# A change to a kernel

A Trainium2 kernel in Tile for eight cores. Each change is traced through the code before it is run; then its result is given, and at the end why.

## The inputs

From the reference program:

~~~python
D_MODEL = 1024
BATCH = 1
SEQ = 1024
DEPTH = 1
SSM_GROUP = 16
SSM_WIDTH = D_MODEL // 2
SSM_GROUPS = SSM_WIDTH // SSM_GROUP
SSM_STATE = 64
CONV_WIDTH = D_MODEL
CONV_K = 3
D_FF = 4 * D_MODEL
NORM_EPS = 1e-6
DT_MIN = 1e-3
DT_MAX = 1e-1
SPLIT_SIZES = (SSM_WIDTH, CONV_WIDTH, CONV_WIDTH, CONV_WIDTH, D_MODEL, D_MODEL)
IN_COLS = sum(SPLIT_SIZES)
SPLIT_POINTS = tuple(int(v) for v in np.cumsum(SPLIT_SIZES)[:-1])
kernel_name = "hybrid_s5_shortconv_gated_block"
~~~

The reference program's inputs, by name, type and shape, before any split over the cores:

~~~text
x: bfloat16 [1, 1024, 1024]
norm_mix_g: bfloat16 [1, 1024]
w_in: bfloat16 [1, 1024, 5632]
b_in: bfloat16 [1, 5632]
lam_re: bfloat16 [1, 32, 64]
lam_im: bfloat16 [1, 32, 64]
log_dt: bfloat16 [1, 32]
ssm_b_re: bfloat16 [1, 32, 64, 16]
ssm_b_im: bfloat16 [1, 32, 64, 16]
ssm_c_re: bfloat16 [1, 32, 16, 64]
ssm_c_im: bfloat16 [1, 32, 16, 64]
ssm_d: bfloat16 [1, 512]
w_glu_a: bfloat16 [1, 512, 1024]
w_glu_b: bfloat16 [1, 512, 1024]
conv_w: bfloat16 [1, 3, 1024]
conv_b: bfloat16 [1, 1024]
w_conv_out: bfloat16 [1, 1024, 1024]
w_out: bfloat16 [1, 1024, 1024]
norm_mlp_g: bfloat16 [1, 1024]
w_ff1: bfloat16 [1, 1024, 4096]
w_ff2: bfloat16 [1, 4096, 1024]
norm_final_g: bfloat16 [1024]
~~~

## The kernel

This version passes the check below. Lines that stand in the diff are not repeated here, as marked.

~~~python
import contextlib
import concourse.bass as bass
import concourse.tile as tile
from concourse import mybir
from concourse.libnrt import (
    PhysicalAddress,
    get_dma_mask_from_physical,
    logical_to_physical_core_id,
)
from concourse.masks import make_identity
BF = mybir.dt.bfloat16
F32 = mybir.dt.float32
AF = mybir.ActivationFunctionType
OP = mybir.AluOpType
POOL = mybir.EngineType.Pool
EPS = 1e-6
MAGIC = 12582912.0
TWO_PI = 6.283185307179586
KEEP = {
    "x_own", "cols", "g_fin", "w_ga", "w_gb", "w_co", "w_o", "w_f1", "x_tl", "pairs", "z_mine", "z_all",
    "c_mine", "c_all", "g_mine", "g_all", "xg", "ident", "sqrt_eps", "colt",
}
def input_shard_spec():
    every = ("core_a", "core_b", "hbm")
    return {
        "lam_re": (None, every, None),
        "lam_im": (None, every, None),
        "log_dt": (None, every),
        "ssm_b_re": (None, every, None, None),
        "ssm_b_im": (None, every, None, None),
        "ssm_c_re": (None, every, None, None),
        "ssm_c_im": (None, every, None, None),
        "ssm_d": (None, every),
        "conv_w": (None, None, every),
        "conv_b": (None, every),
        "w_ff1": (None, None, "hbm"),
        "w_ff2": (None, "hbm", None),
    }
def _peer(arm, rank):
    lg = arm.logical - arm.logical % 8 + rank
    phys = logical_to_physical_core_id(lg, arm.node_id_4, trn_type="TRN2")
    pa = PhysicalAddress.from_phys(phys)
    return pa, get_dma_mask_from_physical(arm.pa.phys, phys)
def kernel(tc: tile.TileContext, ins: dict, outs: list) -> None:
    nc = tc.nc
# ... lines 46 to 52 stand in the diff
        contextlib.ExitStack() as early_stack,
    ):
        early = early_stack.enter_context(tc.tile_pool(name="early", bufs=1))
        def T(name, shape, dt=BF):
            return (sb if name in KEEP else early).tile(shape, dt, name=name)
        ident = T("ident", [128, 128])
        make_identity(nc, ident[:])
        pw_exp = T("pw_exp", [128, 4], F32)
# ... lines 61 to 73 stand in the diff
        w_in = T("w_in", [128, 8, 704])
        rows = T("rows", [16, 128])
        rowt = T("rowt", [21, 128])
# ... lines 77 to 85 stand in the diff
            sy.dma_start(out=x_nat[:, t : t + n, :], in_=xsrc[:, t : t + n, :])
        load_x(0)
        for i, nm in enumerate(("lam_re", "lam_im")):
            s.dma_start(
                out=rows[8 + 4 * i : 12 + 4 * i, :].rearrange("g (h n) -> g h n", h=2),
                in_=ins[nm][0].unsqueeze(1).to_broadcast([4, 2, 64]),
            )
        s.dma_start(out=ldt[:], in_=ins["log_dt"][0].partition_broadcast(128))
# ... lines 94 to 103 stand in the diff
        for i, cn in enumerate(("ssm_c_re", "ssm_c_im")):
            sy.dma_start(
# ... lines 106 to 126 stand in the diff
        w_o = T("w_o", [128, 8, 1024])
        w_f1 = T("w_f1", [128, 8, 2048])
        for dst, name in ((w_gb, "w_glu_b"), (w_ga, "w_glu_a")):
            src = ins[name][0].rearrange("(r g a) d -> g r a d", r=8, g=4)
            for gi in range(4):
                sy.dma_start(out=dst[:, gi, :], in_=src[gi])
        for dst, name, n in ((w_co, "w_conv_out", 8), (w_o, "w_out", 8)):
            src = ins[name][0].rearrange("(k p) d -> p k d", p=128)
            for k in range(n):
                sy.dma_start(out=dst[:, k, :], in_=src[:, k, :])
        src = ins["w_ff1"][0].rearrange("(k p) f -> p k f", p=128)
        for q in range(2):
            for k in range(8):
                sy.dma_start(out=w_f1[:, k, 1024 * q : 1024 * q + 1024], in_=src[:, k, 1024 * q : 1024 * q + 1024])
        z_mine = T("z_mine", [128, 4, 128])
        z_all = T("z_all", [128, 4, 128])
        c_mine = T("c_mine", [128, 8, 128])
        c_all = T("c_all", [128, 8, 128])
        g_mine = T("g_mine", [128, 2, 8, 128])
        g_all = T("g_all", [128, 8, 2, 128])
        V0, V1, V2, V3, V4, V5, V6, V7, NK = 0, 9, 18, 26, 34, 42, 50, 51, 52
        kv = T("kv", [128, NK], F32)
        ph = T("ph", [128, NK], F32)
        cidx = T("cidx", [128, 128], F32)
        iota = lambda o, pat, base: g.iota(o, pattern=pat, base=base, channel_multiplier=0, allow_small_or_imprecise_dtypes=True)
        iota(kv[:, 0:18].rearrange("p (a b) -> p a b", a=2), [[0, 2], [1, 9]], 0)
        iota(kv[:, 18:34].rearrange("p (a b) -> p a b", a=2), [[0, 2], [1, 8]], 1)
        iota(kv[:, 34:50].rearrange("p (a b) -> p a b", a=2), [[0, 2], [-1, 8]], 7)
        v.memset(kv[:, 50:52], 1.0)
        iota(cidx[:], [[1, 128]], 0)
        phases = [(0.25, 0.5), (0.5, 0.75), (0.5, 0.25), (0.75, 0.5), (0.25, 0.0), (0.5, 0.25), (0.25, 0.25), (0.0, 0.0)]
        edges = [V0, V1, V2, V3, V4, V5, V6, V7, NK]
        for i, (a, b) in enumerate(phases):
            v.memset(ph[0:64, edges[i] : edges[i + 1]], a)
            v.memset(ph[64:128, edges[i] : edges[i + 1]], b)
        W2PI = 6.28317
        ph2 = T("ph2", [128, 2], F32)
        rb = T("rb", [128, 2], F32)
        v.memset(ph2[:, 0:1], 0.25)
        v.memset(ph2[0:64, 1:2], 0.0)
        v.memset(ph2[64:128, 1:2], 0.5)
        v.tensor_scalar(out=rb[:], in0=ph2[:], scalar1=W2PI, scalar2=None, op0=OP.mult)
        zwin = T("zwin", [128, 4, 240])
        g.memset(zwin[:], 0.0)
        vbuf = T("vbuf", [128, 10, 128])
        v.memset(vbuf[:, 0:2, 0:1], 0.0)
        def PS(tag, shape, dt, bufs):
# ... lines 174 to 180 stand in the diff
        lam_re, lam_im = cols[:, 8:12], cols[:, 12:16]
# ... lines 182 to 207 stand in the diff
        ssq = T("ssq", [128, 8], F32)
        rstd = T("rstd", [128, 8], F32)
        def squares(half):
            t0 = 4 * half
            for t in range(t0, t0 + 4):
                if t % 2 == 0:
                    s.activation(sq[:], x_nat[:, t, :], AF.Square, accum_out=ssq[:, t : t + 1])
                else:
                    v.scalar_tensor_tensor(out=sq2[:], in0=x_nat[:, t, :], scalar=1.0, in1=x_nat[:, t, :], op0=OP.mult, op1=OP.mult, accum_out=ssq[:, t : t + 1])
        def scale(half):
            t0 = 4 * half
            for p in range(2):
                a = slice(t0 + 2 * p, t0 + 2 * p + 2)
                g.tensor_scalar(out=rstd[:, a], in0=ssq[:, a], scalar1=1.0 / 1024, scalar2=EPS, op0=OP.mult, op1=OP.add)
                g.tensor_tensor(out=rstd[:, a], in0=rstd[:, a], in1=pw_exp[:, 0:2], op=OP.pow)
                for t in range(t0 + 2 * p, t0 + 2 * p + 2):
                    v.tensor_scalar(out=x_nat[:, t, :], in0=x_nat[:, t, :], scalar1=rstd[:, t : t + 1], scalar2=None, op0=OP.mult)
# ... lines 225 to 231 stand in the diff
                    s.activation(xT[:, k, t0 : t0 + 4, :], pt[:], AF.Copy, scale=g_mix(k))
                else:
                    v.tensor_scalar(out=xT[:, k, t0 : t0 + 4, :], in0=pt[:], scalar1=g_mix(k), scalar2=None, op0=OP.mult)
        fl = lambda t: t[:].rearrange("p a b c -> p (a b c)")
        fl3 = lambda t: t.rearrange("p a b -> p (a b)")
        dt_t = T("dt_t", [128, 4], F32)
        lrdt = T("lrdt", [128, 4], F32)
        theta = T("theta", [128, 4], F32)
        turns = T("turns", [128, 4], F32)
        f1 = T("f1", [128, 4], F32)
        f8 = T("f8", [128, 4], F32)
        f8r = T("f8r", [128, 4], F32)
        cyc = T("cyc", [128, 4, NK], F32)
        cyr = T("cyr", [128, 4, NK], F32)
        ex = T("ex", [128, 4, NK], F32)
        pwr = T("pwr", [128, 4, NK], F32)
        rho = T("rho", [128, 4], F32)
        base = T("base", [128, 4, 128], F32)
        rot = T("rot", [128, 2, 4, 128], F32)
        decay = T("decay", [128, 4, 128], F32)
        wn = T("wn", [128, 4, 8, 16])
        ca = T("ca", [128, 4, 9, 16])
        cas = T("cas", [128, 4, 8, 16])
        def ssm_angles():
            s.activation(dt_t[:], ldt[:], AF.Exp)
            v.tensor_tensor(out=theta[:], in0=lam_im, in1=dt_t[:], op=OP.mult)
            v.tensor_tensor(out=lrdt[:], in0=lam_re, in1=dt_t[:], op=OP.mult)
            v.tensor_scalar(out=turns[:], in0=theta[:], scalar1=1.0 / TWO_PI, scalar2=MAGIC, op0=OP.mult, op1=OP.add)
            v.tensor_scalar(out=turns[:], in0=turns[:], scalar1=-MAGIC, scalar2=None, op0=OP.add)
            C1, C2 = 6.28125, 0.0019350051879882812
            C3 = TWO_PI - C1 - C2
            red = theta
            for c in (C1, C2, C3):
                v.scalar_tensor_tensor(out=red[:], in0=turns[:], scalar=-c, in1=red[:], op0=OP.mult, op1=OP.add)
            v.tensor_scalar(out=f1[:], in0=red[:], scalar1=1.0 / TWO_PI, scalar2=-0.5, op0=OP.mult, op1=OP.max)
            v.tensor_scalar(out=f1[:], in0=f1[:], scalar1=0.5, scalar2=8.0, op0=OP.min, op1=OP.mult)
            v.tensor_scalar(out=f8r[:], in0=f1[:], scalar1=MAGIC, scalar2=None, op0=OP.add)
            v.tensor_scalar(out=f8r[:], in0=f8r[:], scalar1=-MAGIC, scalar2=None, op0=OP.add)
            v.tensor_sub(f8[:], f1[:], f8r[:])
            v.tensor_scalar(out=f1[:], in0=f1[:], scalar1=0.125, scalar2=None, op0=OP.mult)
            bc = lambda t: t[:].unsqueeze(2).to_broadcast([128, 4, NK])
            kb = lambda t: t[:].unsqueeze(1).to_broadcast([128, 4, NK])
            v.tensor_tensor(out=cyc[:], in0=bc(f1), in1=kb(kv), op=OP.mult)
            v.tensor_tensor(out=ex[:], in0=bc(lrdt), in1=kb(kv), op=OP.mult)
            v.tensor_tensor(out=cyc[:], in0=cyc[:], in1=kb(ph), op=OP.add)
            v.tensor_scalar(out=cyr[:], in0=cyc[:], scalar1=MAGIC, scalar2=None, op0=OP.add)
            v.scalar_tensor_tensor(out=cyc[:], in0=cyr[:], scalar=-MAGIC, in1=cyc[:], op0=OP.add, op1=OP.subtract)
            s.activation(ex[:], ex[:], AF.Exp)
            s.activation(rho[:], lrdt[:], AF.Exp, scale=8.0)
            fb = f8[:].unsqueeze(2).to_broadcast([128, 4, 128])
            cb = cidx[:].unsqueeze(1).to_broadcast([128, 4, 128])
            g.tensor_tensor(out=base[:], in0=fb, in1=cb, op=OP.mult)
# ... lines 284 to 290 stand in the diff
            g.tensor_copy(decay[:], rho[:].unsqueeze(2).to_broadcast([128, 4, 128]))
            g.memset(decay[:, :, 0:1], 0.0)
        def ssm_matrices():
            er = T("er", [128, 4, 2], F32)
            q = T("q", [128, 4, 2], F32)
            q2 = T("q2", [128, 4, 2], F32)
            den = T("den", [128, 4], F32)
            dn2 = T("dn2", [128, 4], F32)
            v.tensor_tensor(out=den[:], in0=lam_re, in1=lam_re, op=OP.mult)
            v.tensor_tensor(out=dn2[:], in0=lam_im, in1=lam_im, op=OP.mult)
            v.tensor_tensor(out=den[:], in0=den[:], in1=dn2[:], op=OP.add)
            v.reciprocal(den[:], den[:])
            v.tensor_scalar(out=pwr[:, :, V6 : V6 + 1], in0=pwr[:, :, V6 : V6 + 1], scalar1=-1.0, scalar2=None, op0=OP.add)
            v.tensor_tensor(out=er[:], in0=pwr[:, :, V6 : V6 + 2], in1=den[:].unsqueeze(2).to_broadcast([128, 4, 2]), op=OP.mult)
            v.tensor_tensor(out=q[:], in0=er[:], in1=lam_re.unsqueeze(2).to_broadcast([128, 4, 2]), op=OP.mult)
            v.tensor_tensor(out=q2[:], in0=er[:], in1=lam_im.unsqueeze(2).to_broadcast([128, 4, 2]), op=OP.mult)
            v.tensor_tensor(out=q[:, :, 0], in0=q[:, :, 0], in1=q2[:, :, 1], op=OP.add)
            v.tensor_tensor(out=q[:, :, 1], in0=q[:, :, 1], in1=q2[:, :, 0], op=OP.subtract)
            bb = T("bb", [128, 2, 4, 16], F32)
            bt = T("bt", [128, 2, 4, 16], F32)
            qb = lambda i: q[:, :, i].unsqueeze(1).unsqueeze(3).to_broadcast([128, 2, 4, 16])
            v.tensor_tensor(out=bb[:], in0=ynat[:], in1=qb(0), op=OP.mult)
            v.tensor_tensor(out=bt[:], in0=ynat[:], in1=qb(1), op=OP.mult)
            v.tensor_tensor(out=bb[:, 0], in0=bb[:, 0], in1=bt[:, 1], op=OP.subtract)
            v.tensor_tensor(out=bb[:, 1], in0=bb[:, 1], in1=bt[:, 0], op=OP.add)
            g.tensor_copy(zwin[0:64, :, 112:128], bb[0:64, 0])
            g.tensor_copy(zwin[64:128, :, 112:128], bb[64:128, 1])
            def cmul(e, out_t, n, x1, x2, v1, v2, name, tag):
                t1 = early.tile([128, 4, n, 16], F32, name=name + "1", tag=tag + "1", bufs=1)
                t2 = early.tile([128, 4, n, 16], F32, name=name + "2", tag=tag + "2", bufs=1)
                for tt, xx, vi in ((t1, x1, v1), (t2, x2, v2)):
                    a = xx.unsqueeze(2).to_broadcast([128, 4, n, 16])
                    b = pwr[:, :, vi : vi + n].unsqueeze(3).to_broadcast([128, 4, n, 16])
                    e.tensor_tensor(out=tt[:], in0=a, in1=b, op=OP.mult)
                e.tensor_tensor(out=fl(out_t), in0=fl(t1), in1=fl(t2), op=OP.add)
# ... lines 326 to 338 stand in the diff
        def gates(half):
            for i in range(2):
                ps = project(half, 448 + 128 * i)
                s.activation(g_mine[:, i, 4 * half : 4 * half + 4, :], ps[:].rearrange("p (t c) -> p t c", t=4), AF.Sigmoid, bias=tcol(11 + i))
        cg = T("cg", [128, 8, 128])
        cb_ = T("cbg", [128, 8, 128])
        def conv_in(half):
            a = slice(4 * half, 4 * half + 4)
            ps = project(half, 64 + 128)
            s.activation(cg[:, a, :], ps[:].rearrange("p (t c) -> p t c", t=4), AF.Identity, bias=tcol(9))
            ps = project(half, 64 + 256)
            v.scalar_tensor_tensor(out=vbuf[:, 2 + 4 * half : 6 + 4 * half, :], in0=ps[:].rearrange("p (t c) -> p t c", t=4), scalar=tcol(10), in1=cg[:, a, :], op0=OP.add, op1=OP.mult)
            ps = project(half, 64)
            s.activation(cb_[:, a, :], ps[:].rearrange("p (t c) -> p t c", t=4), AF.Identity, bias=tcol(8))
        with tc.collective(
            replica_groups=[list(range(8))],
            shared_outs=[z_all[:], c_all[:], g_all[:]],
            sems=3,
        ) as cc:
            s_z, s_c, s_g = cc.sems
            squares(0)
            scale(0)
# ... lines 361 to 410 stand in the diff
                te.matmul(psx[:, gi, :], wTs[:, gi, :], uT[:, gi, :], start=True, stop=True)
            f3 = lambda t: t.rearrange("p a b -> p (a b)")
            v1 = T("v1", [128, 4, 128], F32)
            v2 = T("v2", [128, 4, 128], F32)
            st = T("st", [128, 4, 128], F32)
            v.tensor_tensor(out=f3(v1[:]), in0=f3(psw[:]), in1=f3(rot[:, 0]), op=OP.mult)
            v.tensor_tensor(out=f3(v2[:]), in0=f3(psx[:]), in1=f3(rot[:, 1]), op=OP.mult)
            v.tensor_tensor(out=f3(v1[:]), in0=f3(v1[:]), in1=f3(v2[:]), op=OP.add)
            v.tensor_tensor_scan(out=f3(st[:]), data0=f3(decay[:]), data1=f3(v1[:]), initial=0.0, op0=OP.mult, op1=OP.add)
            p1 = T("p1", [128, 4, 128])
# ... lines 421 to 427 stand in the diff
                te.matmul(psy[:, gi, 1:128], cas[:, gi].rearrange("p k a -> p (k a)"), p2[:, gi, 0:127], start=False, stop=True)
            s.activation(f3(z_mine[:]), f3(psy[:]), AF.Gelu_apprx_tanh)
            inc = cc.remote_dma_broadcast_einops(z_all[:], z_mine[:], remote_sem=s_z, rearrange="R (S a) g c -> S (R a) g c")
            cc.wait_inc(s_z, inc, acquire=[z_all[:]])
            conv_in(0)
            conv_in(1)
            v.tensor_copy(vbuf[:, 0:2, 1:128], vbuf[:, 8:10, 0:127])
            o1 = T("o1", [128, 8, 128], F32)
            o2 = T("o2", [128, 8, 128], F32)
            v.tensor_scalar(out=o1[:], in0=vbuf[:, 0:8, :], scalar1=tcol(13), scalar2=tcol(16), op0=OP.mult, op1=OP.add)
            v.scalar_tensor_tensor(out=o2[:], in0=vbuf[:, 1:9, :], scalar=tcol(14), in1=o1[:], op0=OP.mult, op1=OP.add)
            v.scalar_tensor_tensor(out=o1[:], in0=vbuf[:, 2:10, :], scalar=tcol(15), in1=o2[:], op0=OP.mult, op1=OP.add)
            v.tensor_tensor(out=c_mine[:], in0=o1[:], in1=cb_[:], op=OP.mult)
            inc = cc.remote_dma_broadcast_einops(c_all[:], c_mine[:], remote_sem=s_c, rearrange="R p S c -> S p R c")
            cc.wait_inc(s_c, inc, acquire=[c_all[:]])
            gates(1)
            inc = cc.remote_dma_broadcast_einops(g_all[:], g_mine[:], remote_sem=s_g, rearrange="R p i S c -> S p R i c")
# ... lines 445 to 451 stand in the diff
                for j in range(4):
                    k = 4 * b + j
                    v.tensor_scalar(out=xg[:, k, :], in0=pt[:, j, :], scalar1=g_mlp(k), scalar2=None, op0=OP.mult)
        early_stack.close()
        early = early_stack.enter_context(tc.tile_pool(name="late", bufs=1, reuse_waits="tile"))
        w_f2 = T("w_f2", [128, 16, 1024])
# ... lines 458 to 481 stand in the diff
                        for k in range(4):
                            te.matmul(ps[:, j, :], w[:, k, c0 : c0 + 128], z_all[:, k, :], start=k == 0, stop=k == 3)
                sg = T("sg%d" % b, [128, 4, 128])
                s.activation(f3(sg[:]), f3(psb[:]), AF.Sigmoid)
# ... lines 486 to 503 stand in the diff
                        c0 = 512 * b + 128 * j
                        for k in range(4 * kh, 4 * kh + 4):
                            te.matmul(psos[b][:, j, :], w_o[:, k, c0 : c0 + 128], m_t[:, k, :], start=k == 0 and j == 0, stop=k == 7 and j == 3)
            for b in range(2):
                pso = psos[b]
                for j in range(4):
                    k = 4 * b + j
                    v.scalar_tensor_tensor(out=hg[:, k, :], in0=pso[:, j, :], scalar=g_mlp(k), in1=xg[:, k, :], op0=OP.mult, op1=OP.add)
                s.activation(mo[:, 4 * b : 4 * b + 4, :], pso[:], AF.Copy)
            for arm in tc.SwitchCoreId([POOL], n=256):
# ... lines 514 to 532 stand in the diff
            f_own = T("f_own", [128, 16, 128])
# ... lines 534 to 540 stand in the diff
                            for k in range(4 * kh, 4 * kh + 4):
                                te.matmul(psf[:, j, :], w_f1[:, k, c0 : c0 + 128], src_t[:, k, :], start=k == 0 and j == 0, stop=k == 7 and j == 3)
                    a = slice(4 * b, 4 * b + 4)
                    r = early.tile([128, 4, 128], BF, name="relu", tag="relu", bufs=2)
# ... lines 545 to 593 stand in the diff
~~~

## The check

Each version is built for the chip and then run in the instruction-level simulator with its race detector on. The run must end, and the outputs must be finite and agree with the reference within bounds. A version can fail by a data race, a semaphore race, a deadlock, NaN or inf, wrong values, a read of memory that it has not written, or a refusal by the build. The simulator fills memory that was never written with NaN and refuses most reads of bytes that still belong to an earlier tile. Tile gives a tile its slot at its first write; tiles of one tag take their slots in the order in which the code first writes them, while other ready work may be reordered; a deadlock over slots is found when the kernel is built.

## Change 1, to the kernel above

~~~diff
--- before.py
+++ after.py
@@ -46,7 +46,6 @@
     out = outs[0]
     v, s, g, te, sy = nc.vector, nc.scalar, nc.gpsimd, nc.tensor, nc.sync
     pid = sy.partition_id()
-    pid_g = g.partition_id()
     with (
         tc.tile_pool(name="sb", bufs=1) as sb,
         tc.tile_pool(name="ps", bufs=1, space=bass.MemoryType.PSUM) as pp,
@@ -61,13 +60,14 @@
         warm = T("warm", [128, 512])
         v.memset(warm[:], 0.0)
         v.memset(pw_exp[:], -0.5)
-        psw_ = pp.tile([128, 512], F32, name="mm", tag="mm", bufs=6)
-        for i in range(13):
+        psw_ = pp.tile([128, 512], F32, name="mm", tag="mm", bufs=5)
+        for i in range(21):
             te.matmul(psw_[:], warm[:, 0:128], warm[:], start=True, stop=True)
-        s.activation(warm[:, 0:1], warm[:, 0:1], AF.Exp)
+        preload = T("preload", [128, 1], F32)
+        s.activation(preload[:], pw_exp[:, 0:1], AF.Exp)
+        ones = T("ones", [1, 128])
+        v.memset(ones[:], 1.0)
         pairs = T("pairs", [128, 128], F32)
-        for n in range(2):
-            v.tensor_tensor(out=pairs[:, 64 * n : 64 * n + 64], in0=ident[:, 0:64], in1=ident[:, 64:128], op=OP.add)
         sqrt_eps = T("sqrt_eps", [128, 1], F32)
         v.memset(sqrt_eps[:], EPS)
         x_nat = T("x_nat", [128, 8, 1024])
@@ -77,9 +77,9 @@
         ldt = T("ldt", [128, 4])
         cnat = T("cnat", [64, 2, 2, 64])
         ynat = T("ynat", [128, 2, 4, 16])
-        b_u = T("b_u", [128, 64])
+        b_u = T("b_u", [1, 64])
         x_own = T("x_own", [128, 1, 1024])
-        g_fin = T("g_fin", [128, 512])
+        g_fin = T("g_fin", [128, 256])
         xsrc = ins["x"][0].rearrange("(c t) d -> c t d", t=8)
         wsrc = ins["w_in"][0].rearrange("(k p) f -> p k f", p=128)
         def load_x(t, n=1):
@@ -94,10 +94,9 @@
         load_x(1)
         load_x(2, 2)
         s.dma_start(out=rows[0:8, :], in_=ins["norm_mix_g"][0].rearrange("(k p) -> k p", p=128))
+        load_x(4, 2)
         sy.dma_start(out=w_in[:, :, 448:704], in_=wsrc[:, :, bass.ds(pid * 256 + 3584, 256)])
-        load_x(4, 2)
         load_x(6, 2)
-        sy.dma_start(out=w_in[:, :, 0:64], in_=wsrc[:, :, bass.ds(pid * 64, 64)])
         for i, bn in enumerate(("ssm_b_re", "ssm_b_im")):
             for h in range(2):
                 sy.dma_start(out=ynat[64 * h : 64 * h + 64, i, :, :], in_=ins[bn][0].rearrange("g n c -> n g c"))
@@ -106,21 +105,37 @@
                 out=cnat[:, i, :, :],
                 in_=ins[cn][0].rearrange("g c n -> (g c) n").unsqueeze(1).to_broadcast([64, 2, 64]),
             )
-        sy.dma_start(out=b_u[:], in_=ins["b_in"][0, bass.ds(pid * 64, 64)].partition_broadcast(128))
+        sy.dma_start(out=w_in[:, :, 0:64], in_=wsrc[:, :, bass.ds(pid * 64, 64)])
+        sy.dma_start(out=b_u[:], in_=ins["b_in"][0:1, bass.ds(pid * 64, 64)])
+        sy.dma_start(
+            out=rowt[11:13, :],
+            in_=ins["b_in"][0, 3584:5632].rearrange("(r i p) -> i r p", i=2, p=128)[:, bass.ds(pid, 1), :],
+        )
+        sy.dma_start(
+            out=rowt[17:21, :].rearrange("g (t a) -> g t a", t=8),
+            in_=ins["ssm_d"][0].rearrange("(g a) -> g a", a=16).unsqueeze(1).to_broadcast([4, 8, 16]),
+        )
+        sy.dma_start(
+            out=rowt[8:11, :],
+            in_=ins["b_in"][0, 512:3584].rearrange("(i r p) -> i r p", i=3, p=128)[:, bass.ds(pid, 1), :],
+        )
+        sy.dma_start(out=rowt[0:8, :], in_=ins["norm_mlp_g"][0].rearrange("(k p) -> k p", p=128))
+        sy.dma_start(out=rowt[13:16, :], in_=ins["conv_w"][0])
+        sy.dma_start(out=rowt[16:17, :], in_=ins["conv_b"][:, :])
         for i, base in ((1, 1536), (2, 2560), (0, 512)):
             sy.dma_start(
                 out=w_in[:, :, 64 + 128 * i : 192 + 128 * i],
                 in_=wsrc[:, :, bass.ds(pid * 128 + base, 128)],
             )
         sy.dma_start(out=x_own[:], in_=xsrc[:, bass.ds(pid, 1), :])
-        x_tl = T("x_tl", [128, 2, 512])
-        for n in range(2):
-            a = slice(512 * n, 512 * n + 512)
+        x_tl = T("x_tl", [128, 4, 256])
+        for n in range(4):
+            a = slice(256 * n, 256 * n + 256)
             sy.dma_start(
-                out=x_tl[64 * n : 64 * n + 64, :, :],
-                in_=xsrc[:, bass.ds(pid, 1), a].rearrange("(h q) o d -> q h (o d)", h=2),
+                out=x_tl[32 * n : 32 * n + 32, :, :],
+                in_=xsrc[:, bass.ds(pid, 1), a].rearrange("(b q) o d -> q b (o d)", b=4),
             )
-            sy.dma_start(out=g_fin[64 * n : 64 * n + 64, :], in_=ins["norm_final_g"][a].partition_broadcast(64))
+            sy.dma_start(out=g_fin[32 * n : 32 * n + 32, :], in_=ins["norm_final_g"][a].partition_broadcast(32))
         w_ga = T("w_ga", [128, 4, 1024])
         w_gb = T("w_gb", [128, 4, 1024])
         w_co = T("w_co", [128, 8, 1024])
@@ -174,7 +189,7 @@
             return pp.tile(shape, dt, name=tag, tag=tag, bufs=bufs)
         cols = T("cols", [128, 16], F32)
         colt = T("colt", [128, 21], F32)
-        psr = PS("tp", [128, 16], BF, 2)
+        psr = PS("tp", [128, 16], BF, 3)
         te.transpose(psr[:], rows[:], ident[0:16, 0:16])
         v.tensor_copy(cols[:], psr[:])
         g_mix = lambda k: cols[:, k : k + 1]
@@ -182,26 +197,13 @@
         g_mlp = lambda k: colt[:, k : k + 1]
         tcol = lambda i: colt[:, i : i + 1]
         dcol = colt[:, 17:21]
+        skip = T("skip", [128, 4, 128])
         def tail_params():
-            q = g
-            q.dma_start(
-                out=rowt[11:13, :],
-                in_=ins["b_in"][0, 3584:5632].rearrange("(r i p) -> i r p", i=2, p=128)[:, bass.ds(pid_g, 1), :],
-            )
-            q.dma_start(
-                out=rowt[8:11, :],
-                in_=ins["b_in"][0, 512:3584].rearrange("(i r p) -> i r p", i=3, p=128)[:, bass.ds(pid_g, 1), :],
-            )
-            q.dma_start(
-                out=rowt[17:21, :].rearrange("g (t a) -> g t a", t=8),
-                in_=ins["ssm_d"][0].rearrange("(g a) -> g a", a=16).unsqueeze(1).to_broadcast([4, 8, 16]),
-            )
-            q.dma_start(out=rowt[0:8, :], in_=ins["norm_mlp_g"][0].rearrange("(k p) -> k p", p=128))
-            q.dma_start(out=rowt[13:16, :], in_=ins["conv_w"][0])
-            q.dma_start(out=rowt[16:17, :], in_=ins["conv_b"][:, :])
-            pst = PS("tp", [128, 21], BF, 2)
+            pst = PS("tp", [128, 21], BF, 3)
             te.transpose(pst[:], rowt[:], ident[0:21, 0:21])
             v.tensor_copy(colt[:], pst[:])
+            for gi in range(4):
+                g.tensor_scalar(out=skip[:, gi, :], in0=ident[:], scalar1=dcol[:, gi : gi + 1], scalar2=None, op0=OP.mult)
         xT = T("xT", [128, 8, 8, 128])
         sq = T("sq", [128, 1024])
         sq2 = T("sq2", [128, 1024])
@@ -225,7 +227,7 @@
         def flip(half):
             t0 = 4 * half
             for k in range(8):
-                pt = PS("tp", [128, 4, 128], BF, 2)
+                pt = PS("tp", [128, 4, 128], BF, 3)
                 for j in range(4):
                     te.transpose(pt[:, j, :], x_nat[:, t0 + j, 128 * k : 128 * k + 128], ident[:])
                 if k % 2 == 0:
@@ -284,7 +286,7 @@
             s.activation(cyc[:], cyc[:], AF.Sin, scale=-6.2831845)
             v.tensor_tensor(out=pwr[:], in0=cyc[:], in1=ex[:], op=OP.mult)
             for i in range(2):
-                e = v if i == 0 else v
+                e = g
                 e.tensor_scalar(out=rot[:, i], in0=base[:], scalar1=ph2[:, i : i + 1], scalar2=MAGIC, op0=OP.add, op1=OP.add)
                 e.scalar_tensor_tensor(out=rot[:, i], in0=rot[:, i], scalar=-MAGIC, in1=base[:], op0=OP.add, op1=OP.subtract)
                 s.activation(rot[:, i], rot[:, i], AF.Sin, scale=-W2PI, bias=rb[:, i : i + 1])
@@ -326,13 +328,13 @@
             cmul(v, wn, 8, bb[:, 0], bb[:, 1], V4, V5, "wn", "wn")
             xc = T("xc", [128, 2, 4, 16], F32)
             for i in range(2):
-                pc = PS("tp", [128, 64], BF, 2)
+                pc = PS("tp", [128, 64], BF, 3)
                 te.transpose(pc[:], cnat[:, i].rearrange("p h n -> p (h n)"), ident[0:64, 0:64])
-                v.tensor_copy(xc[:, i].rearrange("p g c -> p (g c)"), pc[:])
+                s.activation(xc[:, i].rearrange("p g c -> p (g c)"), pc[:], AF.Copy)
             cmul(g, ca, 9, xc[:, 0], xc[:, 1], V0, V1, "ca", "ca")
             cmul(g, cas, 8, xc[:, 0], xc[:, 1], V2, V3, "cs", "ca")
         def project(half, col):
-            ps = PS("mm", [128, 512], F32, 6)
+            ps = PS("mm", [128, 512], F32, 5)
             for k in range(8):
                 te.matmul(ps[:], w_in[:, k, col : col + 128], xT[:, k, 4 * half : 4 * half + 4, :], start=k == 0, stop=k == 7)
             return ps
@@ -361,50 +363,51 @@
             flip(0)
             squares(1)
             scale(1)
+            flip(1)
             ssm_angles()
             tail_params()
             gates(0)
-            flip(1)
             ssm_matrices()
-            psu = PS("mm", [128, 8, 64], F32, 6)
+            v.tensor_tensor(out=pairs[:, 0:32], in0=ident[:, 0:32], in1=ident[:, 32:64], op=OP.add)
+            v.tensor_tensor(out=pairs[:, 32:64], in0=ident[:, 64:96], in1=ident[:, 96:128], op=OP.add)
+            v.tensor_tensor(out=pairs[:, 0:32], in0=pairs[:, 0:32], in1=pairs[:, 32:64], op=OP.add)
+            for n in range(1, 4):
+                v.tensor_copy(pairs[:, 32 * n : 32 * n + 32], pairs[:, 0:32])
+            psu = PS("mm", [128, 8, 64], F32, 5)
             for t in range(8):
+                te.matmul(psu[:, t, :], ones[:], b_u[:], start=True, stop=False)
                 for k in range(8):
-                    te.matmul(psu[:, t, :], xT[:, k, t, :], w_in[:, k, 0:64], start=k == 0, stop=k == 7)
+                    te.matmul(psu[:, t, :], xT[:, k, t, :], w_in[:, k, 0:64], start=False, stop=k == 7)
             u_nat = T("u_nat", [128, 4, 8, 16])
-            v.tensor_tensor(
-                out=u_nat[:],
-                in0=psu[:].rearrange("p t (g a) -> p g t a", g=4),
-                in1=b_u[:].rearrange("p (g a) -> p g a", g=4).unsqueeze(2).to_broadcast([128, 4, 8, 16]),
-                op=OP.add,
-            )
-            ptu = PS("tp", [128, 4, 128], BF, 2)
+            s.activation(u_nat[:], psu[:].rearrange("p t (g a) -> p g t a", g=4), AF.Copy)
+            ptu = PS("tp", [128, 4, 128], BF, 3)
             for gi in range(4):
                 te.transpose(ptu[:, gi, :], u_nat[:, gi].rearrange("p t a -> p (t a)"), ident[:])
             uT = T("uT", [128, 4, 128])
             v.tensor_copy(uT[:], ptu[:])
             wT = T("wT", [128, 4, 128])
             wTs = T("wTs", [128, 4, 128])
-            ptw = PS("tp", [128, 4, 128], BF, 2)
+            ptw = PS("tp", [128, 4, 128], BF, 3)
             for gi in range(4):
                 te.transpose(ptw[:, gi, :], wn[:, gi].rearrange("p t a -> p (t a)"), ident[:])
-            v.tensor_copy(wT[:], ptw[:])
-            v.tensor_copy(wTs[:, :, 0:64], ptw[:, :, 64:128])
-            v.tensor_copy(wTs[:, :, 64:128], ptw[:, :, 0:64])
+            s.activation(wT[:], ptw[:], AF.Copy)
+            s.activation(wTs[:, :, 0:64], ptw[:, :, 64:128], AF.Copy)
+            s.activation(wTs[:, :, 64:128], ptw[:, :, 0:64], AF.Copy)
             dl = T("dl", [128, 4, 128])
-            psd = PS("mm", [128, 4, 128], F32, 6)
-            for gi in range(4):
+            psd = PS("mm", [128, 4, 128], F32, 5)
+            for gi in range(4):
+                te.matmul(psd[:, gi, :], ident[:], skip[:, gi, :], start=True, stop=False)
                 for t in range(8):
                     te.matmul(
                         psd[:, gi, 16 * t : 128],
                         zwin[:, gi, 112 - 16 * t : 240 - 16 * t],
                         ca[:, gi, 0 : 8 - t, :].rearrange("p k a -> p (k a)"),
-                        start=t == 0,
+                        start=False,
                         stop=t == 7,
                     )
-            for gi in range(4):
-                v.scalar_tensor_tensor(out=dl[:, gi, :], in0=ident[:], scalar=dcol[:, gi : gi + 1], in1=psd[:, gi, :], op0=OP.mult, op1=OP.add)
-            psw = PS("mm", [128, 4, 128], F32, 6)
-            psx = PS("mm", [128, 4, 128], F32, 6)
+            s.activation(f3(dl[:]), f3(psd[:]), AF.Copy)
+            psw = PS("mm", [128, 4, 128], F32, 5)
+            psx = PS("mm", [128, 4, 128], F32, 5)
             for gi in range(4):
                 te.matmul(psw[:, gi, :], wT[:, gi, :], uT[:, gi, :], start=True, stop=True)
             for gi in range(4):
@@ -421,7 +424,7 @@
             p2 = T("p2", [128, 4, 128])
             v.tensor_tensor(out=f3(p1[:]), in0=f3(st[:]), in1=f3(rot[:, 0]), op=OP.mult)
             v.tensor_tensor(out=f3(p2[:]), in0=f3(st[:]), in1=f3(rot[:, 1]), op=OP.mult)
-            psy = PS("mm", [128, 4, 128], F32, 6)
+            psy = PS("mm", [128, 4, 128], F32, 5)
             for gi in range(4):
                 te.matmul(psy[:, gi, :], dl[:, gi, :], uT[:, gi, :], start=True, stop=False)
                 te.matmul(psy[:, gi, 1:128], ca[:, gi, 1:9, :].rearrange("p k a -> p (k a)"), p1[:, gi, 0:127], start=False, stop=False)
@@ -445,7 +448,7 @@
             cc.wait_inc(s_g, inc, acquire=[g_all[:]])
             xg = T("xg", [128, 8, 128])
             for b in range(2):
-                pt = PS("tp", [128, 4, 128], BF, 2)
+                pt = PS("tp", [128, 4, 128], BF, 3)
                 for j in range(4):
                     k = 4 * b + j
                     te.transpose(pt[:, j, :], x_own[:, 0, 128 * k : 128 * k + 128], ident[:])
@@ -458,24 +461,25 @@
         src = ins["w_ff2"][0].rearrange("(k p) d -> p k d", p=128)
         for k in range(16):
             sy.dma_start(out=w_f2[:, k, :], in_=src[:, k, :])
+        preload2 = T("preload2", [128, 1], F32)
         hg = T("hg", [128, 8, 128])
         hg_p = T("hg_p", [128, 8, 128])
-        part = T("part", [128, 2, 512])
-        part_p = T("part_p", [128, 2, 512])
-        o_fin = T("o_fin", [128, 2, 512])
-        rank0 = T("rank0", [128, 2, 8, 512])
+        part = T("part", [128, 4, 256])
+        part_p = T("part_p", [128, 4, 256])
+        o_fin = T("o_fin", [128, 4, 256])
+        rank0 = T("rank0", [128, 4, 7, 256])
         with tc.collective(
             replica_groups=[list(range(8))],
             shared_outs=[hg_p[:], part_p[:], rank0[:]],
-            sems=4,
+            sems=7,
         ) as cc:
-            s_h, s_p, s_f0, s_f1 = cc.sems
+            s_h, s_p, s_f = cc.sems[0], cc.sems[1:3], cc.sems[3:7]
             m_t = T("m_t", [128, 8, 128])
             ya = T("ya", [128, 8, 128], F32)
             gall = g_all[:].rearrange("p r i c -> p (r i) c")
             for b in range(2):
-                psa = PS("mm", [128, 4, 128], F32, 6)
-                psb = PS("mm", [128, 4, 128], F32, 6)
+                psa = PS("mm", [128, 4, 128], F32, 5)
+                psb = PS("mm", [128, 4, 128], F32, 5)
                 for ps, w in ((psb, w_gb), (psa, w_ga)):
                     for j in range(4):
                         c0 = 512 * b + 128 * j
@@ -486,18 +490,19 @@
                 a = slice(4 * b, 4 * b + 4)
                 v.tensor_tensor(out=sg[:], in0=sg[:], in1=gall[:, a, :], op=OP.mult)
                 v.tensor_tensor(out=ya[:, a, :], in0=sg[:], in1=psa[:], op=OP.mult)
+            s.activation(preload2[:], sg[:, 0, 0:1], AF.Sqrt)
             for b in range(2):
-                psc = PS("mm", [128, 4, 128], F32, 6)
+                psc = PS("mm", [128, 4, 128], F32, 5)
                 for j in range(4):
                     c0 = 512 * b + 128 * j
                     for k in range(8):
                         te.matmul(psc[:, j, :], w_co[:, k, c0 : c0 + 128], c_all[:, k, :], start=k == 0, stop=k == 7)
                 a = slice(4 * b, 4 * b + 4)
-                yb = T("yb%d" % b, [128, 4, 128], F32)
+                yb = early.tile([128, 4, 128], F32, name="yb", tag="yb", bufs=1)
                 v.tensor_tensor(out=yb[:], in0=psc[:], in1=gall[:, 8 + 4 * b : 12 + 4 * b, :], op=OP.mult)
                 v.tensor_tensor(out=m_t[:, a, :], in0=yb[:], in1=ya[:, a, :], op=OP.add)
             mo = T("mo", [128, 8, 128])
-            psos = [PS("mm", [128, 4, 128], F32, 6) for _ in range(2)]
+            psos = [PS("mm", [128, 4, 128], F32, 5) for _ in range(2)]
             for kh in range(2):
                 for b in range(2):
                     for j in range(4):
@@ -514,19 +519,21 @@
                 pa, mask = _peer(arm, (arm.logical % 8) ^ 1)
                 cc.remote_dma(hg_p[:], hg[:], remote_sem=s_h, pid=pa.pnc, routing_id=pa.rid, dma_engine_mask=mask)
                 cc.wait_inc(s_h, mask.bit_count(), acquire=[hg_p[:]])
-            h = T("h", [128, 2, 512], F32)
-            sq = T("sqh", [128, 512])
-            pth = PS("tp", [128, 2, 4, 128], BF, 2)
+            h = T("h", [128, 4, 256], F32)
+            sq = T("sqh", [128, 256])
+            pth = PS("tp", [128, 4, 2, 128], BF, 3)
+            for b in range(4):
+                for j in range(2):
+                    for n in range(4):
+                        te.transpose(pth[32 * n : 32 * n + 32, b, j, :], mo[:, 2 * n + j, 32 * b : 32 * b + 32], ident[:], tile_position=(0, 32 * n))
             for b in range(2):
-                for n in range(2):
-                    for j in range(4):
-                        te.transpose(pth[64 * n : 64 * n + 64, b, j, :], mo[:, 4 * n + j, 64 * b : 64 * b + 64], ident[:])
-            v.tensor_tensor(out=f3(h[:]), in0=pth[:].rearrange("p a b c -> p (a b c)"), in1=f3(x_tl[:]), op=OP.add)
-            ssq_h = T("ssq_h", [128, 2], F32)
-            inv_h = T("inv_h", [128, 2], F32)
-            for b in range(2):
+                a = slice(2 * b, 2 * b + 2)
+                v.tensor_tensor(out=f3(h[:, a]), in0=pth[:, a].rearrange("p a b c -> p (a b c)"), in1=f3(x_tl[:, a]), op=OP.add)
+            ssq_h = T("ssq_h", [128, 4], F32)
+            inv_h = T("inv_h", [128, 4], F32)
+            for b in range(4):
                 s.activation(sq[:], h[:, b], AF.Square, accum_out=ssq_h[:, b : b + 1])
-            psh = PS("tp", [128, 2], F32, 2)
+            psh = PS("tp", [128, 4], F32, 3)
             te.matmul(psh[:], pairs[:], ssq_h[:], start=True, stop=True)
             v.tensor_scalar(out=inv_h[:], in0=psh[:], scalar1=1.0 / 1024, scalar2=EPS, op0=OP.mult, op1=OP.add)
             v.reciprocal(inv_h[:], inv_h[:])
@@ -534,7 +541,7 @@
             f_par = T("f_par", [128, 16, 128])
             for src_t, dst_t, nm in ((hg, f_own, "a"), (hg_p, f_par, "b")):
                 for b in range(4):
-                    psf = PS("mm", [128, 4, 128], F32, 6)
+                    psf = PS("mm", [128, 4, 128], F32, 5)
                     for kh in range(2):
                         for j in range(4):
                             c0 = 512 * b + 128 * j
@@ -545,49 +552,57 @@
                     s.activation(r[:], psf[:], AF.Relu)
                     v.tensor_tensor(out=dst_t[:, a, :], in0=r[:], in1=r[:], op=OP.mult)
             def ff2(f_t, b):
-                ps = PS("mm", [128, 512], F32, 6)
+                ps = PS("mm", [128, 256], F32, 5)
                 for k in range(16):
-                    for n in range(2):
+                    for n in range(4):
                         te.matmul(
-                            ps[64 * n : 64 * n + 64, :],
-                            f_t[:, k, 64 * b : 64 * b + 64],
-                            w_f2[:, k, 512 * n : 512 * n + 512],
+                            ps[32 * n : 32 * n + 32, :],
+                            f_t[:, k, 32 * b : 32 * b + 32],
+                            w_f2[:, k, 256 * n : 256 * n + 256],
                             start=k == 0,
                             stop=k == 15,
+                            tile_position=(0, 32 * n),
                         )
                 return ps
-            for b in range(2):
+            for b in range(4):
                 ps = ff2(f_par, b)
                 s.activation(part[:, b, :], ps[:], AF.Copy)
-            for arm in tc.SwitchCoreId([POOL], n=256):
-                pa, mask = _peer(arm, (arm.logical % 8) ^ 1)
-                cc.remote_dma(part_p[:], part[:], remote_sem=s_p, pid=pa.pnc, routing_id=pa.rid, dma_engine_mask=mask)
-                cc.wait_inc(s_p, mask.bit_count(), acquire=[part_p[:]])
-            ssf = T("ssf", [128, 2], F32)
-            rf = T("rf", [128, 2], F32)
-            for b, s_f in ((0, s_f0), (1, s_f1)):
+                if b % 2 == 1:
+                    a = slice(b - 1, b + 1)
+                    for arm in tc.SwitchCoreId([POOL], n=256):
+                        pa, mask = _peer(arm, (arm.logical % 8) ^ 1)
+                        cc.remote_dma(part_p[:, a], part[:, a], remote_sem=s_p[b // 2], pid=pa.pnc, routing_id=pa.rid, dma_engine_mask=mask)
+                        cc.wait_inc(s_p[b // 2], mask.bit_count(), acquire=[part_p[:, a]])
+            ssf = T("ssf", [128, 4], F32)
+            rf = T("rf", [128, 4], F32)
+            for b in range(4):
                 ps = ff2(f_own, b)
                 c = slice(b, b + 1)
                 v.scalar_tensor_tensor(out=h[:, b], in0=part_p[:, b], scalar=inv_h[:, c], in1=h[:, b], op0=OP.mult, op1=OP.add)
                 v.scalar_tensor_tensor(out=h[:, b], in0=ps[:], scalar=inv_h[:, c], in1=h[:, b], op0=OP.mult, op1=OP.add)
                 s.activation(sq[:], h[:, b], AF.Square, accum_out=ssf[:, c])
-                psn = PS("tp", [128, 1], F32, 2)
+                psn = PS("tp", [128, 1], F32, 3)
                 te.matmul(psn[:], pairs[:], ssf[:, c], start=True, stop=True)
                 s.activation(rf[:, c], psn[:], AF.Sqrt, scale=1.0 / 1024, bias=sqrt_eps[:])
                 v.reciprocal(rf[:, c], rf[:, c])
                 v.scalar_tensor_tensor(out=o_fin[:, b], in0=h[:, b], scalar=rf[:, c], in1=g_fin[:], op0=OP.mult, op1=OP.mult)
                 for arm in tc.SwitchCoreId([POOL], n=256):
                     me = arm.logical % 8
-                    pa, mask = _peer(arm, 0)
-                    cc.remote_dma(rank0[:, b, me, :], o_fin[:, b, :], remote_sem=s_f, pid=pa.pnc, routing_id=pa.rid, dma_engine_mask=mask)
                     if me == 0:
                         total = 0
-                        for r in range(8):
+                        for r in range(1, 8):
                             p = logical_to_physical_core_id(arm.logical + r, arm.node_id_4, trn_type="TRN2")
                             total += get_dma_mask_from_physical(p, arm.pa.phys).bit_count()
-                        cc.wait_inc(s_f, total, acquire=[rank0[:, b]])
-        osrc = out[0].rearrange("(b q r) (n d) -> b n q r d", b=2, q=64, n=2)
+                        cc.wait_inc(s_f[b], total, acquire=[rank0[:, b]])
+                    else:
+                        pa, mask = _peer(arm, 0)
+                        cc.remote_dma(rank0[:, b, me - 1, :], o_fin[:, b, :], remote_sem=s_f[b], pid=pa.pnc, routing_id=pa.rid, dma_engine_mask=mask)
+        osrc = out[0].rearrange("(b q r) (n d) -> b n q r d", b=4, q=32, n=4)
         with tc.If(pid == 0):
-            for b in range(2):
-                for n in range(2):
-                    sy.dma_start(out=osrc[b, n], in_=rank0[64 * n : 64 * n + 64, b])
+            for b in range(4):
+                for n in range(4):
+                    a = slice(32 * n, 32 * n + 32)
+                    sy.dma_start(out=osrc[b, n, :, 0, :], in_=o_fin[a, b])
+                for n in range(4):
+                    a = slice(32 * n, 32 * n + 32)
+                    sy.dma_start(out=osrc[b, n, :, 1:8, :], in_=rank0[a, b])
~~~

### Trace

1. The diff, hunk by hunk.
 - `pid_g` is removed.
 - Warm-up: tag `mm` goes from 6 to 5 bufs; 21 warm matmuls; new `preload` and `ones`; `pairs` is filled later.
 - `b_u` becomes `[1, 64]`, `g_fin` becomes `[128, 256]`.
 - `load_x(4, 2)` and the `w_in[:, :, 0:64]` load move; the `rowt` loads move from the Pool queue to SP; `x_tl` becomes `[128, 4, 256]` in 32-partition pieces.
 - Tag `tp` goes from 2 to 3 bufs; `tail_params` now writes `skip`.
 - The `rot` arithmetic moves to GpSimd; `xc` copies move to ScalarE.
 - Middle: `flip(1)` comes earlier, `pairs` is built, a bias matmul goes into `psu`, a skip matmul goes into `psd`, and evacuations move to ScalarE, one of them written `s.activation(f3(dl[:]), f3(psd[:]), AF.Copy)`.
 - Late part: `preload2`; `part`, `part_p`, `o_fin` as `[128, 4, 256]`; `rank0` `[128, 4, 7, 256]`; seven semaphores; `yb` under one tag.
 - Tail: transposes and `ff2` in 32-wide column tiles; two exchanges of `part`; four gathers; rank 0 stores its own `o_fin`.

2. PSUM slots. `mm` 5 plus `tp` 3 gives 8, against 6 plus 2 before. The largest `mm` tile is `[128, 512]` F32 = 2048 bytes, one bank. `pth` is 4·2·128·2 = 2048 bytes, one bank. The total is exactly the 8 banks of 2 KiB per partition. In the middle section `psu`, `psd`, `psw`, `psx`, `psy` are five `mm` tiles, each read by an instruction that needs no later `mm` tile before it. `psos` holds two at once. Space closes.

3. Head of the kernel. `preload` reads `pw_exp[:, 0:1]`, written by `v.memset(pw_exp[:], -0.5)` just above, so no NaN there. `pid_g` was used only by two of the removed Pool DMAs; their SP replacements use `pid`. All rows of `rowt` are still covered: 0–7, 8–10, 11–12, 13–15, 16, 17–20. `te.transpose(pst[:], rowt[:], ...)` reads all 21, and Tile tracks the read after the DMA writes. Closed.

4. `x_tl` and `pairs`. For n = 0, partitions 0–31 take columns 0–255; n = 2 takes partitions 64–95 and columns 512–767; n = 3 takes partitions 96–127 and columns 768–1023. The `b` block holds c = 32b + q. `pairs[:, 0:32]` sums the four 32-column blocks of the identity, so entry (p, m) is 1 when p mod 32 = m, and it is copied to blocks 1, 2 and 3. The matmul with `ssq_h` then adds the four partition quarters of one token. The reads of `pairs` come after these writes in the code. Arithmetic closed.

5. The bias in `psu`. Does `start=True` on each `t` destroy another group? `psu` is 8·64·4 = 2048 bytes, one bank. At t = 0 the K = 1 matmul of `ones[:]` and `b_u[:]` writes columns 0–63, then eight matmuls with `start=False` add. At t = 3 the start clears the bits of the whole bank, but t = 0, 1, 2 are already finished. The Trainium skill's PSUM page says that only bits are cleared, not data, and that PSUM writes land in issue order. At t = 7 the same holds. Both operands start at partition 0 and were written by `v.memset(ones[:], 1.0)` and the `b_u` DMA. Closed.

6. The skip in `psd`. `ident.T @ skip[:, gi, :]` gives diag(dcol) over all 128 columns with `start=True`. The eight `zwin` matmuls then write columns 16t to 127 with `start=False`, and their bits are set. `skip` is written in `tail_params` by GpSimd from SBUF operands `ident` and `colt`, after `v.tensor_copy(colt[:], pst[:])`, and that call precedes `psd`. The sum is what the removed `scalar_tensor_tensor` produced. Closed as arithmetic.

7. The evacuation of `psd`: `s.activation(f3(dl[:]), f3(psd[:]), AF.Copy)`. Who defines `f3` before this line? The unchanged code after the hunk shows `te.matmul(psx[:, gi, :], ...)` followed by `f3 = lambda t: t.rearrange("p a b -> p (a b)")`. The new call stands before `psw = PS("mm", ...)`, hence before both the `psw` and `psx` loops and before that assignment. Could an earlier binding exist? The earlier helpers are `fl`, with four dimensions, and `fl3`, which has the same body as `f3` but another name. The left-out ranges are 46–52, 61–73, 77–85, 94–103, 106–126, 174–180, 182–207, 225–231, 284–290, 326–338 and 361–410 up to this point. Each of them is a diff hunk's old side, so its lines are printed, and none binds `f3`.

8. Would a global name help? `f3 = lambda ...` sits inside `with` blocks of `kernel`, and a `with` block opens no new scope, so `f3` is local to `kernel` for the whole function. The call does not sit in a nested function that would run later; it runs straight through at the level of the `with tc.collective(...)` body. No loop goes back over the assignment. Python therefore raises UnboundLocalError while the kernel is being traced, before any schedule exists. The old code used `f3` first in `v.tensor_tensor(out=f3(v1[:]), ...)`, after the assignment, so the moved evacuation is what introduces the fault.

9. Remaining places, briefly. In `ff2`, each n writes its own quadrant, 32n to 32n + 31, with 256 F32 columns; `start=k == 0` clears only that quadrant, so four open groups do not disturb one another. `tile_position=(0, 32 * n)` matches the output start partition. The transposes into `pth` use the same positions, and each writes aligned pairs.

10. Semaphores and gather. `s_p` has two entries, for b = 1 and b = 3, each with its own half of `part_p`. `s_f` has four entries, one per b. Rank 0 counts r = 1 to 7 and ranks 1 to 7 write slots 0 to 6 of `rank0`, so count and slots agree. Stores cover row 0 from `o_fin` and rows 1–7 from `rank0`. `yb` with one buffer is read before its second write. GpSimd's `rot` instructions use only SBUF operands, which its lack of PSUM access allows; whether that engine accepts `scalar_tensor_tensor` the Trainium skill does not say. No fault is needed from there.

11. Weighing. The use of `f3` before its only assignment is certain, is independent of timing, and is met while the kernel function is still being traced. Nothing from the later sections can be reached first. The forecast is that the kernel never gets built, falling to the category of a build that refuses it.

Verdict before the run: the build refuses it (chance of passing: 3 in 100).

### Result

The version was refused by the build.

~~~text
ValueError: I-454: Engine Pool is invalid for TensorScalarPtr instruction. Must be DVE. A scalar_tensor_tensor runs only on the Vector engine (DVE), and the compiler refuses the program. Use nc.vector.scalar_tensor_tensor
~~~

## Trying a fix

The message says that a scalar_tensor_tensor was given to Pool, while only the Vector engine runs it. The change turned `e = v if i == 0 else v` into `e = g`, so `e.scalar_tensor_tensor(out=rot[:, i], ...)` goes to Pool. `ssm_angles()` reaches it before the `psd` evacuation, so the `f3` fault of steps 7 and 8 is never met. It still stands: `fl3` has the same body and is bound early enough. A repair that stays on Pool must form (rot - MAGIC) - base with instructions that Pool takes. The vector form would also do, but the change moves this arithmetic to GpSimd, so a `tensor_scalar` add and a `tensor_tensor` subtract replace it in the same order. No other printed line sends a scalar_tensor_tensor to `g`; `cmul(g, ...)` issues only `tensor_tensor`.

~~~diff
--- before.py
+++ after.py
@@ -289,5 +289,6 @@
                 e = g
                 e.tensor_scalar(out=rot[:, i], in0=base[:], scalar1=ph2[:, i : i + 1], scalar2=MAGIC, op0=OP.add, op1=OP.add)
-                e.scalar_tensor_tensor(out=rot[:, i], in0=rot[:, i], scalar=-MAGIC, in1=base[:], op0=OP.add, op1=OP.subtract)
+                e.tensor_scalar(out=rot[:, i], in0=rot[:, i], scalar1=-MAGIC, scalar2=None, op0=OP.add)
+                e.tensor_tensor(out=rot[:, i], in0=rot[:, i], in1=base[:], op=OP.subtract)
                 s.activation(rot[:, i], rot[:, i], AF.Sin, scale=-W2PI, bias=rb[:, i : i + 1])
             g.tensor_copy(decay[:], rho[:].unsqueeze(2).to_broadcast([128, 4, 128]))
@@ -406,5 +407,5 @@
                         stop=t == 7,
                     )
-            s.activation(f3(dl[:]), f3(psd[:]), AF.Copy)
+            s.activation(fl3(dl[:]), fl3(psd[:]), AF.Copy)
             psw = PS("mm", [128, 4, 128], F32, 5)
             psx = PS("mm", [128, 4, 128], F32, 5)
~~~

Both new Pool instructions are kinds that the kernel already issues from `g`, work on SBUF only and add no tile or semaphore. The subtraction keeps its order, so the values stay the same. `fl3` removes the unbound name that the first fault hid. What remains is code that the build had not reached: the 32-wide column tiles, the seven semaphores and the gather of seven slots. Their counts agree when recounted, so a pass is likelier than not. Chance of passing: 77 in 100.

The patched version passed the check.

The pass confirms that Pool takes the `tensor_scalar` and `tensor_tensor` pair and that `fl3` serves at the `psd` evacuation; the patched version was not run on a chip. The patch cures the fault and keeps the `rot` arithmetic on GpSimd, at the price of one more Pool instruction per trip. No run tested either edit alone.

## Why change 1 failed

The deciding rule comes from the message: a `scalar_tensor_tensor` runs only on the Vector engine. Before the change `e` was `v` in both trips of the `rot` loop, which kept the instruction there.

The second fault follows a rule of Python: a name assigned anywhere in a function is local to it, unless it is declared global or nonlocal, so it cannot be read before its assignment. The old code first used `f3` after that assignment. No run met this fault.

On a chip. The build refuses this version, so no program exists and nothing reaches a chip.

The trace in hindsight. The forecast was right that the build would refuse the version, but by a wrong cause: the message reports the Pool instruction, not `f3`. Steps 7, 8 and 11 decided it.

Step 11 is false in saying that the use of `f3` "is met while the kernel function is still being traced": an earlier section, `ssm_angles()`, is refused before the `psd` lines run.

Step 10 asked the right question, whether GpSimd accepts `scalar_tensor_tensor`, then dropped it with "No fault is needed from there"; the message settles that doubt. Steps 7 and 8 hold by the printed code as to where `f3` is bound, but the first run did not get that far, so the UnboundLocalError that step 8 says Python raises was not what ended it. The patched version no longer uses the name there.

To carry over. When a change moves instructions to another engine by rebinding an engine variable, check every method called through it: here `tensor_scalar` was accepted on Pool and `scalar_tensor_tensor` was not. With two build faults, order them by where their calls run, not by where their helper functions are defined.
